# A change to a kernel

A Trainium2 kernel in raw Bass for eight cores. Each change is traced through the code before it is run; then its result is given, and at the end why.

## The inputs

From the reference program:

~~~python
D_MODEL = 1024
BATCH = 1
SEQ = 2048
DEPTH = 1
MIX_WIDTH = D_MODEL
HGRN_WIDTH = D_MODEL // 2
HGRN_EXPAND = 128
HGRN_HEADS = HGRN_WIDTH // HGRN_EXPAND
HGRN_DV = HGRN_WIDTH // HGRN_HEADS
HGRN_CHUNK = 64
FOX_WIDTH = MIX_WIDTH - HGRN_WIDTH
FOX_HEAD_DIM = 64
FOX_HEADS = FOX_WIDTH // FOX_HEAD_DIM
Q_BLOCK = 128
D_FF = 4 * D_MODEL
NORM_EPS = 1e-6
SPLIT_SIZES = (HGRN_WIDTH, HGRN_WIDTH, HGRN_WIDTH, HGRN_WIDTH,
               FOX_WIDTH, FOX_WIDTH, FOX_WIDTH, FOX_HEADS)
IN_COLS = sum(SPLIT_SIZES)
SPLIT_POINTS = tuple(int(v) for v in np.cumsum(SPLIT_SIZES)[:-1])
kernel_name = "hymba_hgrn2_fox_hybrid"
_drawn_inputs = setup_inputs
def setup_inputs(seed: int = 0) -> dict:
    key = jax.random.key(seed)
    ks = jax.random.split(key, 12)
    f32 = jnp.float32
    x = jax.random.normal(ks[0], (BATCH, SEQ, D_MODEL), f32)
    lower_bounds = 0.1 * jax.random.normal(ks[1], (DEPTH, HGRN_WIDTH), f32)
    norm1_w = 1.0 + 0.02 * jax.random.normal(ks[2], (DEPTH, D_MODEL), f32)
    w_in = jax.random.normal(ks[3], (DEPTH, D_MODEL, IN_COLS), f32) * D_MODEL ** -0.5
    fox_f_bias = jax.random.uniform(ks[4], (DEPTH, FOX_HEADS), f32, minval=0.0, maxval=3.0)
    q_norm_w = 1.0 + 0.02 * jax.random.normal(ks[5], (DEPTH, FOX_HEAD_DIM), f32)
    k_norm_w = 1.0 + 0.02 * jax.random.normal(ks[6], (DEPTH, FOX_HEAD_DIM), f32)
    hgrn_norm_w = 1.0 + 0.02 * jax.random.normal(ks[7], (DEPTH, HGRN_DV), f32)
    w_out = jax.random.normal(ks[8], (DEPTH, MIX_WIDTH, D_MODEL), f32) * MIX_WIDTH ** -0.5
    norm2_w = 1.0 + 0.02 * jax.random.normal(ks[9], (DEPTH, D_MODEL), f32)
    w_up = jax.random.normal(ks[10], (DEPTH, D_MODEL, D_FF), f32) * D_MODEL ** -0.5
    w_down = jax.random.normal(ks[11], (DEPTH, D_FF, D_MODEL), f32) * D_FF ** -0.5
    return {"x": x, "lower_bounds": lower_bounds, "norm1_w": norm1_w, "w_in": w_in,
            "fox_f_bias": fox_f_bias, "q_norm_w": q_norm_w, "k_norm_w": k_norm_w,
            "hgrn_norm_w": hgrn_norm_w, "w_out": w_out, "norm2_w": norm2_w,
            "w_up": w_up, "w_down": w_down}
def setup_inputs(seed=0):
    import zlib
    import numpy as np
    out = dict(_drawn_inputs(seed))
    spreads = {}
    factors = {'q_norm_w': 8.0, 'k_norm_w': 8.0, 'hgrn_norm_w': 6.681, 'norm2_w': 3.372}
    for name, (base, spread) in spreads.items():
        noise = np.random.default_rng([zlib.crc32(name.encode()), seed]).standard_normal(out[name].shape)
        drawn = base * np.exp(spread * noise) if base else spread * noise
        out[name] = __import__('jax').numpy.asarray(drawn.astype(out[name].dtype))
    for name, factor in factors.items():
        out[name] = (out[name] * factor).astype(out[name].dtype)
    return out
~~~

## The kernel

This version passes the check below. Parts that the changes do not touch are left out, as marked.

~~~python
from contextlib import ExitStack
import concourse.bass as bass
from concourse import mybir
F32 = mybir.dt.float32
F32R = mybir.dt.float32r
ALU = mybir.AluOpType
ACT = mybir.ActivationFunctionType
AX = mybir.AxisListType
CORES = 8
P = 128
BANK = 512
S = 2048
DM = 1024
DT = DM // P
TT = S // P
OWN = TT // CORES
EARLIER = TT - OWN
HH = 4
FH = 8
FD = 64
# ... lines 21 to 25 left out
LV = 7
LATE = 204 * 1024
HQ, HG, FQ, HF0, FK, FV, HI, HF, OUT0, OUT1 = range(10)
# ... lines 29 to 35 left out
PAIRS = DT // 2
POOL_PAIR = PAIRS - 2
SLOT = [g % 2 if g <= HF else (g + 1) % 2 if g <= OUT1 else (2, 1, 0)[(g - UP[0]) % 3] for g in range(GROUPS)]
BEFORE = [max((b for b in range(g) if SLOT[b] == SLOT[g]), default=None) for g in range(GROUPS)]
LAST = TT - 2
JOBS = [(g, n) for g in (HQ, HG, FQ, HF0, FK, FV) for n in range(OWN)] + [(g, n) for n in range(OWN, LAST) for g in (FK, FV)]
JOBS += [(g, n) for g in (FK, FV) for n in range(LAST, TT)] + [(HI, n) for n in range(OWN)]
TURNS = OWN
# ... lines 44 to 49 stand in the diff
PIECES = len(ROWS)
BOTH = PARTS
ROW_AT = [0, S - (BETWEEN + 1) * P]
SMALL = {"lb": BANK, "qk_w": 2 * FD, "hgrn_w": P, "f_bias": FH, "ff": DT * FH, "pad": FH * TT}
SMALL_AT = {name: sum(list(SMALL.values())[:i]) for i, name in enumerate(SMALL)}
# ... lines 55 to 79 left out
class Shared:
    def __init__(self, nc, ctx):
        def sb(name, shape, dt=F32):
            return ctx.enter_context(nc.sbuf_tensor(name, shape, dt))
        def sem(name):
            return ctx.enter_context(nc.semaphore(name))
# ... lines 86 to 94 left out
        self.ff = self.packed("ff").rearrange("p (d h) -> p d h", d=DT)
        self.pad = self.packed("pad")
        self.raw = sb("raw", [P, PAIRS, 2, BANK])
        self.w_hi = [sb(f"w_hi{k}", [P, DT, BANK], F32R) for k in range(2)]
        self.w_lo = [sb(f"w_lo{k}", [P, DT, BANK], F32R) for k in range(2)]
        self.rstd = sb("rstd", [P, TT])
# ... lines 101 to 104 left out
        self.banks = ctx.enter_context(nc.psum_tensor("banks", [P, 8, BANK], F32))
# ... lines 106 to 110 left out
        self.turn_stored, self.v_stored = ([sem(f"{n}_stored{k}") for k in range(2)] for n in ("turn", "v"))
    def packed(self, name):
        return self.small[:, SMALL_AT[name]:SMALL_AT[name] + SMALL[name]]
    def wait_used(self, eng, g):
# ... lines 115 to 118 left out
        elif g == HI:
            eng.wait_ge(self.i_ready, EARLIER)
# ... lines 121 to 129 left out
    def wait_lo(self, eng, g, k):
        if k == POOL_PAIR:
            eng.wait_ge(self.lo_pool, g + 1)
        else:
            eng.wait_ge(self.lo_dve, (PAIRS - 1) * g + (k if k < POOL_PAIR else k - 1) + 1)
def load_group(sp, c, weights, g, pairs=range(PAIRS)):
    for k in pairs:
        if g >= 1:
            c.wait_lo(sp, g - 1, k)
        sp.dma_start(c.raw[:, k], weights[SAME.get(g, g), :, 2 * k:2 * k + 2, :]).then_inc(c.raw_in[k], 16)
def cut_hi(nc, act, c, g, pairs=range(PAIRS)):
    for k in pairs:
        act.wait_ge(c.raw_in[k], 16 * (g + 1))
        if k == pairs[0] and BEFORE[g] is not None:
            c.wait_used(act, BEFORE[g])
        nc.scalar.copy(c.w_hi[SLOT[g]][:, 2 * k:2 * k + 2, :], c.raw[:, k]).then_inc(c.w_hi_done, 1)
def cut_lo(ops, c, g, k, done):
    ops.tensor_tensor(c.w_lo[SLOT[g]][:, 2 * k:2 * k + 2, :], c.raw[:, k], c.w_hi[SLOT[g]][:, 2 * k:2 * k + 2, :].bitcast(F32),
                      ALU.subtract).then_inc(done, 1)
def cut_lo_pool(nc, pool, c, g):
    pool.wait_ge(c.w_hi_done, PAIRS * g + POOL_PAIR + 1)
    cut_lo(nc.gpsimd, c, g, POOL_PAIR, c.lo_pool)
def cut_lo_dve(nc, dve, c, g, pairs=range(PAIRS)):
    for k in pairs:
        if k != POOL_PAIR:
            dve.wait_ge(c.w_hi_done, PAIRS * g + k + 1)
            cut_lo(nc.vector, c, g, k, c.lo_dve)
class Tiles:
    HALVES = (slice(0, DT // 2), slice(DT // 2, DT))
    ALL = slice(0, DT)
    def __init__(self, nc, ctx, arena, x):
        def sem(name):
            return ctx.enter_context(nc.semaphore("x_" + name))
        self.nc, self.x = nc, x
# ... lines 164 to 187 stand in the diff
    def cut_hi(self, act, c, m, half=None):
        ds, count = self.part(m, half)
        act.wait_ge(self.scaled_done, count)
        if 2 <= m < TT + 2:
            act.wait_ge(c.acc_ready, JOB[(FV, m - 2)] + 1)
        elif TT + 2 <= m < SECOND + 2:
            act.wait_ge(c.acc_ready, JOB[(HI, m - 2 - TT)] + 1)
        elif m >= SECOND + 2:
            act.wait_ge(c.i_ready, m - 2 - SECOND + 1)
        self.nc.scalar.copy(self.hi[:, m % 2, ds], self.raw[:, m % 2, ds]).then_inc(self.hi_done, 1)
    def cut_lo(self, dve, m, half=None):
        ds, count = self.part(m, half)
        dve.wait_ge(self.hi_done, count)
        self.nc.vector.tensor_tensor(self.lo[:, m % 2, ds], self.raw[:, m % 2, ds], self.hi[:, m % 2, ds].bitcast(F32),
                                     ALU.subtract).then_inc(self.lo_done, 1)
# ... lines 203 to 209 stand in the diff
                last = three_pass(self.nc, out, x_hi, x_lo, w_hi, w_lo, d == 0, d == DT - 1)
                continue
            if d % 2 == 0:
                pe.wait_ge(c.w_hi_done, PAIRS * g + d // 2 + 1)
            self.nc.tensor.matmul(out, x_hi, w_hi, start=d == 0, stop=False)
            self.nc.tensor.matmul(out, x_lo, w_hi, start=False, stop=False)
            if d % 2 == 1:
                c.wait_lo(pe, g, d // 2)
                for e in (d - 1, d):
                    last = self.nc.tensor.matmul(out, self.hi[:, m % 2, e, :], c.w_lo[SLOT[g]][:, e, :], start=False,
                                                 stop=e == DT - 1)
        return last
class WithinOwn:
    WIDTH = OWN * P
    FIRST, SECOND = range(4), range(4, LV + 1)
    def __init__(self, nc, c, ctx, arena, level_ps, small_ps, kdt):
        def sem(name):
            return ctx.enter_context(nc.semaphore("r_" + name))
# ... lines 228 to 236 left out
        (self.mask_step, self.blank, self.kept, self.turned, self.turn_out, self.lnf_done, self.b_done, self.eb_done, self.d_done, self.e_done,
         self.ql_done, self.k_done, self.kl_done, self.decay_done, self.a_ready, self.masked_done, self.a_done, self.kdt_ready,
         self.kdt_done, self.kv_ready, self.kv_done) = (sem(n) for n in (
# ... lines 240 to 277 left out
    def copy_turned(self, act, j):
        act.wait_ge(self.turned, j + 1)
        dst = (self.q, self.f)[j // OWN][:, :, OWN - 1 - j % OWN, :]
# ... lines 281 to 318 left out
    def dve_queries(self, dve, h, levels):
        for lvl in levels:
            if lvl < LV:
                dve.wait_ge(self.e_done, 8 * h + lvl + 1)
                dst, src, by = (self.halves(ap, lvl)[:, :, 1, :] for ap in (self.ql[:, lvl, :], self.flat(self.q, h), self.e[:, lvl, :]))
            else:
                dve.wait_ge(self.eb_done, h + 1)
                self.nc.vector.tensor_copy(self.c.decay[:, h:h + 1], self.eb[:, P - 1:P]).then_inc(self.decay_done, 1)
                dst, src, by = self.c.q_decayed[:, h, :], self.flat(self.q, h), self.eb[:]
# ... lines 328 to 340 left out
    def pool_keys(self, pool, h, levels):
        pool.wait_ge(self.k_done, h + 1)
        for lvl in levels:
            pool.wait_ge(self.e_done, 8 * h + lvl + 1)
            if lvl < LV:
                pool.wait_ge(self.a_ready, OWN * h)
                dst, src, by = (self.halves(ap, lvl)[:, :, 0, :] for ap in (self.kl[:, lvl, :], self.k[:], self.e[:, lvl, :]))
            else:
                pool.wait_ge(self.kdt_ready, h)
                dst, src, by = self.kd[:], self.k[:], self.e[:, LV, :]
            self.nc.gpsimd.tensor_tensor(dst, src, by, ALU.mult).then_inc(self.kl_done, 1)
# ... lines 352 to 368 left out
class HeadKeys:
# ... lines 370 to 373 left out
    def load_queries(self, sp, h):
        pair, dims = h // 2, slice(h % 2 * FD, (h % 2 + 1) * FD)
        src = self.q_in.rearrange("(part pair) p t -> pair p part t", part=2)[pair][dims]
        for half in range(2):
            sp.dma_start(self.q[half * FD:(half + 1) * FD].bitcast(F32), src).then_inc(self.q_loaded, 16)
    def load(self, sp, h, cols=slice(0, S)):
        pair, dims = h // 2, slice(h % 2 * FD, (h % 2 + 1) * FD)
        for part in range(2):
            sp.dma_start(self.kst[part * FD:(part + 1) * FD, cols].bitcast(F32),
                         self.k_in[part * FH // 2 + pair][dims, cols]).then_inc(self.kst_loaded, 16)
def first_pass(nc, c, ctx, block, tiles, arena, head_keys, inp, q_out, k_out, v_out, cum_out):
    def sb(name, shape, dt=F32):
        return arena.put("p_" + name, shape, dt)
    def sem(name):
        return ctx.enter_context(nc.semaphore("p_" + name))
    level_ps, small_ps = c.banks[:, 5:7].rearrange("p b (l t) -> p (b l) t", t=P), c.banks[:, 7]
    kdt = arena.late("p_kdt", [P, HH, P])
# ... lines 391 to 397 stand in the diff
    gate2 = sb("gate2", [P, 2, 2 * FH])
    gate, soft, sums_in, sums_ex = (sb(n, [P, FH, TT]) for n in ("gate", "soft", "sums_in", "sums_ex"))
    keep = sb("keep", [P, FH, TT])
    cb = sb("cb", [P, P])
    v_stage, cb_t = sb("v_stage", [P, 2, BANK]), sb("cb_t", [P, P])
    work, sig, normed, turned, qss, qrs = (arena.late("p_" + n, shape, dt) for n, shape, dt in (
        ("work", [P, BANK], F32), ("sig", [P, BANK], F32), ("normed", [P, 2, BANK], F32), ("turned", [P, 2, FH, P], F32R),
        ("qss", [P, FH], F32), ("qrs", [P, FH], F32)))
    ff_hi, ff_ready, lb_step, lb_act = (sem(n) for n in ("ff_hi", "ff_ready", "lb_step", "lb_act"))
    x_tok_in, x_squared, ss_step, rstd_done = (sem(n) for n in ("x_tok_in", "x_squared", "ss_step", "rstd_done"))
    squared, sig_done, f_sig, f_step, weighed, head_sums, head_rstd, normed_done, turn_hi = (sem(n) for n in (
        "squared_heads", "sig_done", "f_sig", "f_step", "weighed", "head_sums", "head_rstd", "normed_done", "turn_hi"))
    turn_ready, turn_out, g_step, gate_ready, gate_copied, gate_turned, gate_read, gate_split = (sem(n) for n in (
        "turn_ready", "turn_out", "g_step", "gate_ready", "gate_copied", "gate_turned", "gate_read", "gate_split"))
    gl_dve, gl_act, gl_pe = (sem(n) for n in ("gl_dve", "gl_act", "gl_pe"))
# ... lines 413 to 416 left out
    def part_of(n):
        h, part = divmod(n - OWN, 3)
        return (h, part) if h < HH else (None, None)
    @block.sync
    def _(sp):
# ... lines 422 to 426 left out
        def load_tokens(n):
            sp.wait_ge(x_squared, n)
            sp.dma_start(x_tok[:], inp["x_tok"][n]).then_inc(x_tok_in, 16)
        def store_v(n):
# ... lines 431 to 449 stand in the diff
        load_group(sp, c, inp["weights"], FK)
        load_group(sp, c, inp["weights"], FV)
        for r in range(TURNS):
            store_turn(r)
        tiles.load(sp, OWN + 1)
# ... lines 455 to 464 left out
        tiles.load(sp, TT)
        store_turn(TURNS + LAST - 1)
        tiles.load(sp, TT + 1)
        sp.wait_ge(within.a_done, OWN * HH)
        for k in range(2):
# ... lines 470 to 479 stand in the diff
        store_v(TT - 1)
        tiles.load(sp, SECOND)
        tiles.load(sp, SECOND + 1)
    @block.gpsimd
    def _(pool):
        def constants():
# ... lines 486 to 491 left out
            nc.gpsimd.memset(c.eps_fd[:], FD * EPS).then_inc(made, 1)
# ... lines 493 to 504 left out
        def token_rstd(n):
            pool.wait_ge(x_squared, n + 1)
            nc.gpsimd.tensor_tensor(ss[:, n:n + 1], ss[:, n:n + 1], c.eps_dm[:], ALU.add).then_inc(ss_step, 1)
            pool.wait_ge(ss_step, n + 1)
            nc.gpsimd.tensor_tensor(c.rstd[:, n:n + 1], ss[:, n:n + 1], c.neg_half[:, 0:1], ALU.pow).then_inc(rstd_done, 1)
        def rstd_of_heads(g, n):
# ... lines 511 to 513 left out
            nc.gpsimd.tensor_tensor(qrs[:], qss[:], c.eps_fd[:], ALU.add).then_inc(head_rstd, 1)
            pool.wait_ge(head_rstd, 3 * i + 1)
            nc.gpsimd.tensor_tensor(qrs[:], qrs[:], c.neg_half[:], ALU.pow).then_inc(head_rstd, 1)
# ... lines 517 to 528 stand in the diff
            cut_lo_pool(nc, pool, c, g)
        within.blank_keys(pool)
        for n in range(OWN):
            rstd_of_heads(FK, n)
        token_rstd(OWN)
        for n in range(OWN, TT):
            h, part = part_of(n)
# ... lines 536 to 545 left out
    def _(act):
        def square_x(n):
            act.wait_ge(x_tok_in, 16 * (n + 1))
            nc.scalar.activation(x_tok[:], x_tok[:], ACT.Square, accum_out=ss[:, n:n + 1]).then_inc(x_squared, 1)
        def square_heads(g, n):
# ... lines 551 to 557 stand in the diff
                act.wait_ge(c.turn_stored[r % 2], 16 * (r // 2))
            nc.scalar.copy(turned[:, r % 2, 0:PAIRS].rearrange("p g t -> p (g t)"), turn_ps[:, r % 2]).then_inc(turn_hi, 1)
# ... lines 560 to 566 stand in the diff
            act.wait_ge(gl_act, 1)
            nc.scalar.activation(soft[:], soft[:], ACT.Exp, scale=-1.0).then_inc(gl_act, 1)
# ... lines 569 to 601 stand in the diff
        for n in range(OWN):
            square_heads(FK, n)
            within.copy_turned(act, n)
        copy_turn(TURNS)
        within.copy_turned(act, OWN)
        tiles.cut_hi(act, c, OWN)
        within.copy_turned(act, OWN + 1)
        within.act_logs(act, 0)
        for n in range(OWN, TT):
            h, part = part_of(n)
            if n + 1 < TT:
                square_x(n + 1)
                tiles.cut_hi(act, c, n + 1)
            if part == 0:
                within.act_exponents(act, h, within.FIRST)
            elif part == 1:
# ... lines 618 to 637 stand in the diff
        def bank(g, n):
# ... lines 639 to 645 stand in the diff
        def output_gate(n):
            src = bank(HG, n)
            dve.wait_ge(sig_done, n + 1)
            nc.vector.scalar_tensor_tensor(c.g_own[:, n], src, c.rstd[:, n:n + 1], sig[:], ALU.mult, ALU.mult).then_inc(c.acc_free, 1)
            dve.wait_ge(c.acc_free, JOB[(HG, n)] + 1)
            by_head = c.g_own[:, n].rearrange("p (h e) -> p h e", h=HH)
            nc.vector.tensor_tensor(by_head, by_head, c.hgrn_w[:].unsqueeze(1).broadcast_to([P, HH, P]), ALU.mult).then_inc(g_step, 1)
        def forget(n):
            dst = within.f_tok[:, n]
            dve.wait_ge(f_sig, n + 1)
            nc.vector.tensor_tensor(dst, dst, c.one_less[:], ALU.mult).then_inc(c.acc_free, 1)
            dve.wait_ge(c.acc_free, JOB[(HF0, n)] + 1)
            nc.vector.tensor_tensor(dst, dst, c.lb[:], ALU.add).then_inc(f_step, 1)
        def inputs(n):
            nc.vector.tensor_scalar(c.v_own[:, n], bank(HI, n), c.rstd[:, n:n + 1], None, ALU.mult).then_inc(c.acc_free, 1)
        def weigh_heads(g, n):
            i, w = norm_index(g, n), int(g == FK)
            src = bank(g, n)
            dve.wait_ge(squared, i + 1)
            if i >= 2:
                dve.wait_ge(turn_ready, i - 1)
            nc.vector.tensor_tensor(heads(normed[:, i % 2]), heads(src), c.qk_w[:, w:w + 1, :].broadcast_to([P, FH, FD]),
                                    ALU.mult).then_inc(c.acc_free, 1)
            dve.wait_ge(head_rstd, 3 * i)
            nc.vector.tensor_reduce(qss[:], heads(work[:]), AX.X, ALU.add).then_inc(head_sums, 1)
        def norm_heads(g, n):
            i = norm_index(g, n)
            dve.wait_ge(c.acc_free, JOB[(g, n)] + 1)
# ... lines 674 to 676 left out
        def low_turn(r):
            dve.wait_ge(turn_hi, r + 1)
            high, low = (turned[:, r % 2, k * PAIRS:(k + 1) * PAIRS].rearrange("p g t -> p (g t)") for k in range(2))
            nc.vector.tensor_tensor(low, turn_ps[:, r % 2], high.bitcast(F32), ALU.subtract).then_inc(turn_out, 1)
        def value(n):
            src = bank(FV, n)
            if n >= 2:
                dve.wait_ge(c.v_stored[n % 2], 16 * (n // 2))
            nc.vector.tensor_scalar(v_stage[:, n % 2], src, c.rstd[:, n:n + 1], None, ALU.mult).then_inc(c.acc_free, 1)
        def gate_copy(n):
            dve.wait_ge(gate_ready, n + 1)
            if n >= 2:
                dve.wait_ge(gate_turned, n - 1)
            nc.vector.tensor_copy(gate_t[:, n % 2, :], misc[0:2 * FH, P:2 * P]).then_inc(gate_copied, 1)
        def gate_logits(n):
# ... lines 692 to 695 left out
            nc.vector.tensor_scalar(gate2[:, n % 2], misc[:, 2 * P:2 * P + 2 * FH], c.rstd[:, n:n + 1], None, ALU.mult).then_inc(gate_read, 1)
# ... lines 697 to 711 left out
        def gate_padded():
            dve.wait_ge(gl_pe, 1)
            nc.vector.tensor_tensor(cb[:], c.pad, misc[:, 0:P], ALU.subtract).then_inc(gl_dve, 1)
        def lower_bounds():
            dve.wait_ge(lb_act, 1)
            nc.vector.reciprocal(c.lb[:], c.one_less[:]).then_inc(lb_step, 1)
        def lower_bounds_left():
            dve.wait_ge(lb_step, 2)
            nc.vector.tensor_tensor(c.one_less[:], c.one_less[:], c.lb[:], ALU.mult).then_inc(lb_step, 1)
            dve.wait_ge(lb_step, 3)
            nc.vector.tensor_tensor(c.lb[:], c.one_less[:], c.one_less[:], ALU.subtract).then_inc(lb_step, 1)
            dve.wait_ge(lb_step, 4)
            nc.vector.tensor_scalar(c.one_less[:], c.lb[:], -1.0, 1.0, ALU.mult, ALU.add).then_inc(lb_step, 1)
            dve.wait_ge(lb_step, 5)
# ... lines 726 to 749 stand in the diff
        nc.vector.tensor_scalar(c.hgrn_w[:], c.hgrn_w[:], float(P) ** 0.5, None, ALU.mult).then_inc(c.dve_made, 1)
# ... lines 751 to 760 stand in the diff
        weigh_heads(FQ, 1)
        cut_lo_dve(nc, dve, c, FK, (0, 1))
        norm_heads(FQ, 1)
# ... lines 764 to 774 stand in the diff
        tiles.scale(dve, OWN)
        gate_logits(0)
        weigh_heads(FK, 0)
        norm_heads(FK, 0)
        gate_copy(1)
        weigh_heads(FK, 1)
        norm_heads(FK, 1)
        gate_logits(1)
        value(0)
        tiles.cut_lo(dve, OWN)
        low_turn(TURNS)
# ... lines 786 to 792 stand in the diff
            if part in (0, 1):
                within.dve_differences(dve, h, (within.FIRST, within.SECOND)[part])
            if n + 1 < TT:
                tiles.cut_lo(dve, n + 1)
            gate_logits(n)
# ... lines 798 to 826 stand in the diff
        within.dve_states(dve)
    @block.tensor
# ... lines 829 to 842 stand in the diff
                m = nc.tensor.matmul(misc[0:FH, P:2 * P], ff_cat[:, d, 0:FH], tiles.lo[:, n % 2, d, :], start=False, stop=d == DT - 1)
            m.then_inc(gate_ready, 1)
        def turn_gates(n):
            pe.wait_ge(gate_copied, n + 1)
            nc.tensor.transpose(misc[:, 2 * P:2 * P + 2 * FH], gate_t[:, n % 2, :], c.ident[0:2 * FH, 0:2 * FH]).then_inc(gate_turned, 1)
        def turn(r):
            pe.wait_ge(normed_done, r + 1)
            if r >= 2:
                pe.wait_ge(turn_out, r - 1)
            for pair in range(PAIRS):
                at = slice(pair * P, (pair + 1) * P)
                m = nc.tensor.transpose(turn_ps[:, r % 2, at], normed[:, r % 2, at], c.ident[:])
            m.then_inc(turn_ready, 1)
        def gate_products():
            pe.wait_ge(gl_dve, 5)
# ... lines 858 to 873 stand in the diff
        within.turn_tokens(pe, 0)
        job(FK, 1)
# ... lines 876 to 885 left out
        for n in range(OWN, LAST):
            h, part = part_of(n)
# ... lines 888 to 891 left out
            if part == 2:
                within.pe_levels(pe, h, 0)
                within.pe_key(pe, h)
            job(FV, n)
            if part == 2:
                within.pe_levels(pe, h, 1)
# ... lines 898 to 918 stand in the diff
STEPS = 2 * FH
MIXES = [[(t, d) for d in (4, 5, 6)] for t in (0, 1)] + [[(t, d) for d in range(4)] for t in (1, 0)] + [[(0, 7), (1, 7)]]
QUARTERS = [(t, k) for k in range(CW) for t in range(OWN)]
USES = [(kind, h, r) for h in range(FH - 1) for kind in ("score", "turn") for r in range(PIECES)]
USES += [("mix", 0, 0), ("score", FH - 1, 0), ("score", FH - 1, 1), ("mix", 0, 1)] + [("score", FH - 1, r) for r in range(2, PIECES)]
USES += [("turn", FH - 1, k) for k in range(4)] + [("mix", 0, 2)] + [("turn", FH - 1, k) for k in range(4, PIECES)]
USES += [("mix", 0, 3), ("mix", 0, 4)] + [("quarter", 0, j) for j in range(len(QUARTERS))]
USE = {use: i for i, use in enumerate(USES)}
def second_pass(nc, c, ctx, block, tiles, arena, head_keys, inp, v_in, cum_in, out):
    def sb(name, shape, dt=F32, over=None, skip=0):
        return arena.put("a_" + name, shape, dt, over=over and "a_" + over, skip=skip)
    def sem(name):
        return ctx.enter_context(nc.semaphore("a_" + name))
# ... lines 932 to 936 left out
    v_raw, vcat = sb("v_raw", [P, TT, 2, FD]), sb("vcat", [P, TT, 2, FD], F32R)
    cb = sb("cb", [P, 1, S])
    pt_hi, pt_lo = sb("pt_hi", [P, 2, BANK], F32R), sb("pt_lo", [P, 2, BANK], F32R)
# ... lines 940 to 955 left out
    acc = [c.banks[:, k] for k in range(2)]
    o_ps, e_ps, state_ps = (c.banks[:, k] for k in range(2, 5))
# ... lines 958 to 962 left out
        sem(n) for n in ("sig_done", "f_step", "f_done", "key_done", "ln_done", "lnf_hi_done", "lnf_lo_done", "e_ready",
                         "e_done", "kd_done", "state_done", "v_done"))
# ... lines 965 to 977 left out
    def turn_blocks(k):
        if k < BOTH:
            return [(qt, BETWEEN + 1 + 2 * k + j) for j in range(2) for qt in range(OWN)]
        return [(0, HT * (k - BOTH) + j) for j in range(HT)]
# ... lines 982 to 989 left out
    def _(sp):
# ... lines 991 to 1006 left out
        for s in range(EARLIER):
# ... lines 1008 to 1010 left out
            if s % 2 == 1:
                sp.wait_ge(s_ready, PIECES * (h + 1))
                head_keys.load(sp, h + 1)
                head_keys.load_queries(sp, h + 1)
                load_sums(h + 1)
                if h % 2 == 1:
# ... lines 1017 to 1023 stand in the diff
        sp.dma_start(w2[:], bcast(inp["norm2_w"], DM)).then_inc(w2_in, 16)
        for g in range(UP[0], GROUPS):
            load_group(sp, c, inp["weights"], g)
        for j, (t, k) in enumerate(QUARTERS):
# ... lines 1028 to 1031 left out
    def _(pool):
        def cut_values(h):
# ... lines 1034 to 1036 left out
            nc.gpsimd.tensor_copy(vcat[:, :, 0, :], v_raw[:, :, h % 2, :]).then_inc(v_hi, 1)
# ... lines 1038 to 1071 left out
    def _(act):
# ... lines 1073 to 1214 left out
    def _(dve):
# ... lines 1216 to 1225 left out
        def inputs(s):
            if s < EARLIER:
                dve.wait_ge(c.i_ready, s + 1)
                if s >= 2:
                    dve.wait_ge(state_done, s - 1)
                nc.vector.tensor_scalar(v[:, s % 2], acc[1][:], c.rstd[:, OWN + s:OWN + s + 1], None, ALU.mult).then_inc(v_done, 1)
        def score(h, *rs):
            for r in rs:
                qt, part = ROWS[r]
# ... lines 1235 to 1244 left out
                nc.vector.tensor_tensor_reduce(out=probabilities(qt, at, end), in0=ring("score", h, r)[:], in1=cb[:, 0, at:end],
                                               scale=1.0, scalar=start, op0=ALU.add, op1=ALU.min,
# ... lines 1247 to 1250 left out
                nc.vector.tensor_tensor(pt_lo[:, k % 2, :], ring("turn", h, k)[:], pt_hi[:, k % 2, :].bitcast(F32),
                                        ALU.subtract).then_inc(t_lo, 1)
        def finish(h):
# ... lines 1254 to 1256 left out
            two = o_ps[:, OWN * P:2 * OWN * P].rearrange("p (j part e) -> p j part e", part=2, e=FD)
            dst = c.fox[:, :, h * FD:(h + 1) * FD]
# ... lines 1259 to 1315 left out
        def hidden(b):
# ... lines 1317 to 1319 left out
            f_group, two = b // 2, slice(2 * (b % 2), 2 * (b % 2) + 2)
# ... lines 1321 to 1406 left out
    def _(pe):
        def half(g, s, i):
            if s < EARLIER:
# ... lines 1410 to 1413 left out
                ds = range(DT // 2) if i == 0 else range(DT // 2, DT)
# ... lines 1415 to 1445 left out
        def bank_free(use):
            if USE[use] >= ST_RING:
                kind, h, r = USES[USE[use] - ST_RING]
                pe.wait_ge({"score": scored, "turn": t_lo, "mix": mt_lo_done, "quarter": ht_lo_done}[kind], PIECES * h + r + 1)
        def scores(h, *rs):
            for r in rs:
                qt, part = ROWS[r]
# ... lines 1453 to 1457 left out
                bank = ring("score", h, r)
# ... lines 1459 to 1462 left out
                nc.tensor.matmul(bank[:], q[:, 1, mine], kst[:, at:end], start=False, stop=True).then_inc(s_ready, 1)
        def turn(h, *ks):
            for k in ks:
                bank_free(("turn", h, k))
                if k == 0:
                    pe.wait_ge(p_ready, 2 * h + 2)
                for i, (qt, key_tile) in enumerate(turn_blocks(k)):
                    m = nc.tensor.transpose(ring("turn", h, k)[:, i * P:(i + 1) * P],
                                            probabilities(qt, key_tile * P, (key_tile + 1) * P), c.ident[:])
                m.then_inc(t_ready, 1)
        def values(h, *ks):
            for k in ks:
                if k == 0:
# ... lines 1476 to 1488 stand in the diff
            for qt in range(OWN):
                m = nc.tensor.transpose(o_ps[:, (OWN + qt) * P:(OWN + qt + 1) * P], ot[:, qt * P:(qt + 1) * P], c.ident[:])
            m.then_inc(fold_ready, 1)
        def recurrence(i):
            t = OWN - 1 - i
            if i == 0:
                pe.wait_ge(e_done, EARLIER)
# ... lines 1496 to 1515 left out
        def project(t, k, *ds):
            g = OUT0 + k
            if ds[0] == HH:
                if k == 0:
                    pe.wait_ge(v_done if t else sig_done, EARLIER)
                else:
                    pe.wait_ge(mixed, HH * (OWN - t))
            for d in ds:
                pe.wait_ge(mt_lo_done, 1 + next(j for j, blocks in enumerate(MIXES) if (t, d) in blocks))
# ... lines 1525 to 1538 left out
        def up(f_group, hidden_tiles=range(HT), ds=range(DT)):
            g = UP[f_group]
            for k in hidden_tiles:
# ... lines 1542 to 1546 left out
                bank = up_ps[b % 4][:, (k % 2) * OWN * P:(k % 2 + 1) * OWN * P]
                for d in ds:
                    if k == hidden_tiles[0]:
                        c.wait_lo(pe, g, d // 2)
                    nc.tensor.matmul(bank, c.w_hi[SLOT[g]][:, d, hid], ht_hi[:, d, :], start=d == 0 and k % 2 == 0, stop=False,
                                     skip_group_check=True)
                    nc.tensor.matmul(bank, c.w_hi[SLOT[g]][:, d, hid], ht_lo[:, d, :], start=False, stop=False, skip_group_check=True)
                    m = nc.tensor.matmul(bank, c.w_lo[SLOT[g]][:, d, hid], ht_hi[:, d, :], start=False, stop=d == DT - 1,
                                         skip_group_check=True)
# ... lines 1556 to 1678 left out
        tiles = Tiles(nc, ctx, arena, inp["x_t"])
# ... lines 1680 to 1701 left out
def kernel(x, lower_bounds, norm1_w, w_in, fox_f_bias, q_norm_w, k_norm_w, hgrn_norm_w, w_out, norm2_w, w_up, w_down):
# ... lines 1703 to 1730 left out
    inp = {name: nc.dram_tensor("in_" + name, a.shape, mybir.dt.from_np(a.dtype), kind="ExternalInput").ap()
# ... lines 1732 to 1737 left out
~~~

## The check

Each version is built for the chip and then run in the instruction-level simulator with its race detector on. The run must end, and the outputs must be finite and agree with the reference within bounds. A version can fail by a data race, a semaphore race, a deadlock, NaN or inf, wrong values, a read of memory that it has not written, or a refusal by the build. The simulator fills memory that was never written with NaN and refuses most reads of bytes that still belong to an earlier tile.

## Change 1, to the kernel above

~~~diff
--- before.py
+++ after.py
@@ -44,6 +44,9 @@
 SECOND = TT + OWN
 BETWEEN = CORES - 1
 JOB = {job: j for j, job in enumerate(JOBS)}
+FIRST_BANK = {HQ: 0, HG: 2, FQ: 5, HF0: 0, FK: 5, FV: 0, HI: 0}
+ACC = [FIRST_BANK[g] + n if n < OWN else (n - LAST if n >= LAST else int(g == FV)) for g, n in JOBS]
+LEFT = [max((i for i in range(j) if ACC[i] == ACC[j]), default=None) for j in range(len(JOBS))]
 PARTS = S // BANK
 PLACE = [0, BETWEEN + 1, *range(1, BETWEEN + 1), *range(BETWEEN + 2, TT)]
 ROWS = [(0, part) for part in range(PARTS)] + [(1, part) for part in range(PARTS // 2, PARTS)]
@@ -164,24 +167,23 @@
         self.raw = arena.put("x_raw", [P, 2, DT, P])
         self.hi, self.lo = arena.put("x_hi", [P, 2, DT, P], F32R), arena.put("x_lo", [P, 2, DT, P], F32R)
         self.w1 = arena.put("x_w1", [P, DT])
-        self.first_in, self.x_in = ([sem(f"{n}{k}") for k in range(2)] for n in ("first_in", "in"))
+        self.first_in, self.x_in = ([sem(f"{n}{k}") for k in range(count)] for n, count in (("first_in", 2 * OWN), ("in", 2)))
         self.w1_in, self.w1_ready, self.scaled_done, self.hi_done, self.lo_done = (
             sem(n) for n in ("w1_in", "w1_ready", "scaled", "hi_done", "lo_done"))
-    def load_first(self, sp, half):
+    def load_first(self, sp, m, half):
         ds = self.HALVES[half]
-        sp.dma_start(self.raw[:, 0, ds], self.x[0][:, ds]).then_inc(self.first_in[half], 16)
+        sp.dma_start(self.raw[:, m, ds], self.x[m][:, ds]).then_inc(self.first_in[OWN * half + m], 16)
     def load(self, sp, m):
-        if m >= 2:
-            sp.wait_ge(self.lo_done, m)
+        sp.wait_ge(self.lo_done, m + 1)
         sp.dma_start(self.raw[:, m % 2], self.x[m % TT]).then_inc(self.x_in[m % 2], 16)
     def part(self, m, half):
-        return (self.ALL, m + 2) if half is None else (self.HALVES[half], half + 1)
+        return (self.ALL, m + 1 + OWN) if half is None else (self.HALVES[half], OWN * half + m + 1)
     def scale(self, dve, m, half=None):
         ds, _ = self.part(m, half)
-        if m == 0:
-            dve.wait_ge(self.first_in[half], 16)
+        if m < OWN:
+            dve.wait_ge(self.first_in[OWN * half + m], 16)
         else:
-            dve.wait_ge(self.x_in[m % 2], 16 * ((m + 1) // 2))
+            dve.wait_ge(self.x_in[m % 2], 16 * (m // 2))
         self.nc.vector.tensor_tensor(self.raw[:, m % 2, ds], self.raw[:, m % 2, ds],
                                      self.w1[:, ds].unsqueeze(2).broadcast_to([P, ds.stop - ds.start, P]),
                                      ALU.mult).then_inc(self.scaled_done, 1)
@@ -203,7 +205,7 @@
     def product(self, pe, c, out, g, m, first_use, ds=range(DT)):
         for d in ds:
             if d in (ds[0], DT // 2):
-                pe.wait_ge(self.lo_done, 1 if m == 0 and d < DT // 2 else m + 2)
+                pe.wait_ge(self.lo_done, m + 1 if m < OWN and d < DT // 2 else m + 1 + OWN)
             x_hi, x_lo = self.hi[:, m % 2, d, :], self.lo[:, m % 2, d, :]
             w_hi, w_lo = c.w_hi[SLOT[g]][:, d, :], c.w_lo[SLOT[g]][:, d, :]
             if not first_use:
@@ -391,7 +393,7 @@
     within = WithinOwn(nc, c, ctx, arena, level_ps, small_ps, kdt)
     x_tok, ss = sb("x_tok", [P, DM]), sb("ss", [P, TT])
     ff_cat = sb("ff_cat", [P, DT, 2 * FH], F32R)
-    acc = c.banks[:, 0:2]
+    acc = [c.banks[:, bank] for bank in ACC]
     turn_ps = c.banks[:, 2:4]
     misc = c.banks[:, 4]
     gate_t = sb("gate_t", [2 * FH, 2, P])
@@ -431,19 +433,19 @@
             sp.wait_ge(c.acc_free, JOB[(FV, n)] + 1)
             sp.dma_start(v_out[PLACE[n]], v_stage[:, n % 2]).then_inc(c.v_stored[n % 2], 16)
         sp.dma_start(tiles.w1[:], inp["norm1_w"]).then_inc(tiles.w1_in, 16)
-        tiles.load_first(sp, 0)
+        tiles.load_first(sp, 0, 0)
         load_group(sp, c, inp["weights"], HQ, (0,))
-        tiles.load_first(sp, 1)
-        load_group(sp, c, inp["weights"], HQ, (1, 2))
-        tiles.load(sp, 1)
-        load_group(sp, c, inp["weights"], HQ, (3,))
-        load_group(sp, c, inp["weights"], HG, (0, 1))
+        tiles.load_first(sp, 1, 0)
+        load_group(sp, c, inp["weights"], HQ, (1,))
+        tiles.load_first(sp, 0, 1)
+        tiles.load_first(sp, 1, 1)
+        load_group(sp, c, inp["weights"], HQ, (2, 3))
+        load_group(sp, c, inp["weights"], HG)
+        load_group(sp, c, inp["weights"], FQ, (0, 1))
         load_tokens(0)
-        load_group(sp, c, inp["weights"], HG, (2, 3))
+        load_group(sp, c, inp["weights"], FQ, (2, 3))
         load_tokens(1)
-        load_group(sp, c, inp["weights"], FQ, (0, 1))
         sp.dma_start(c.small[:], inp["small"]).then_inc(c.small_in, 16)
-        load_group(sp, c, inp["weights"], FQ, (2, 3))
         load_group(sp, c, inp["weights"], HF0)
         tiles.load(sp, OWN)
         load_tokens(OWN)
@@ -470,10 +472,11 @@
             sp.wait_ge(c.turn_stored[k], 16 * ((TURNS + TT - 2) // 2))
         head_keys.load(sp, 0, slice(0, S - 2 * P))
         head_keys.load_queries(sp, 0)
+        load_group(sp, c, inp["weights"], HF, (0, 1))
         store_turn(TURNS + LAST)
-        load_group(sp, c, inp["weights"], HF, (0, 1))
+        load_group(sp, c, inp["weights"], HF, (2,))
         store_v(LAST)
-        load_group(sp, c, inp["weights"], HF, (2, 3))
+        load_group(sp, c, inp["weights"], HF, (3,))
         store_turn(TURNS + TT - 1)
         sp.wait_ge(gl_act, 4)
         sp.dma_start(cum_out, cb_t[:]).then_inc(c.cum_stored, 16)
@@ -517,12 +520,11 @@
             pool.wait_ge(head_rstd, 3 * i + 2)
             nc.gpsimd.tensor_tensor(qrs[:], qrs[:], c.rstd[:, n:n + 1].broadcast_to([P, FH]), ALU.mult).then_inc(head_rstd, 1)
         constants()
-        cut_lo_pool(nc, pool, c, HQ)
-        token_rstd(0)
-        cut_lo_pool(nc, pool, c, HG)
-        token_rstd(1)
-        for g in (FQ, HF0):
+        for g in (HQ, HG, FQ):
             cut_lo_pool(nc, pool, c, g)
+        for n in range(OWN):
+            token_rstd(n)
+        cut_lo_pool(nc, pool, c, HF0)
         for n in range(OWN):
             rstd_of_heads(FQ, n)
         for g in (FK, FV):
@@ -551,7 +553,7 @@
             act.wait_ge(rstd_done, n + 1)
             act.wait_ge(c.acc_ready, JOB[(g, n)] + 1)
             act.wait_ge(head_sums, norm_index(g, n))
-            nc.scalar.activation(work[:], acc[:, JOB[(g, n)] % 2, :], ACT.Square, scale=c.rstd[:, n:n + 1]).then_inc(squared, 1)
+            nc.scalar.activation(work[:], acc[JOB[(g, n)]], ACT.Square, scale=c.rstd[:, n:n + 1]).then_inc(squared, 1)
         def copy_turn(r):
             act.wait_ge(turn_ready, r + 1)
             if r >= 2:
@@ -560,7 +562,7 @@
         def sigmoid(g, n, dst, done, count):
             act.wait_ge(rstd_done, n + 1)
             act.wait_ge(c.acc_ready, JOB[(g, n)] + 1)
-            nc.scalar.activation(dst, acc[:, JOB[(g, n)] % 2, :], ACT.Sigmoid, scale=c.rstd[:, n:n + 1]).then_inc(done, 1)
+            nc.scalar.activation(dst, acc[JOB[(g, n)]], ACT.Sigmoid, scale=c.rstd[:, n:n + 1]).then_inc(done, 1)
         def log_sigmoid():
             act.wait_ge(gl_dve, 1)
             nc.scalar.activation(soft[:], gate[:], ACT.Abs).then_inc(gl_act, 1)
@@ -569,33 +571,33 @@
             act.wait_ge(gl_act, 2)
             nc.scalar.activation(soft[:], soft[:], ACT.Ln, bias=1.0).then_inc(gl_act, 1)
         def lower_bounds():
+            act.wait_ge(c.small_in, 16)
             act.wait_ge(lb_step, 1)
             nc.scalar.activation(c.one_less[:], c.one_less[:], ACT.Exp).then_inc(lb_act, 1)
         tiles.cut_hi(act, c, 0, 0)
-        cut_hi(nc, act, c, HQ, (0, 1))
+        cut_hi(nc, act, c, HQ, (0,))
+        tiles.cut_hi(act, c, 1, 0)
+        cut_hi(nc, act, c, HQ, (1,))
         tiles.cut_hi(act, c, 0, 1)
-        cut_hi(nc, act, c, HQ, (2,))
-        cut_hi(nc, act, c, HQ, (3,))
-        tiles.cut_hi(act, c, 1)
-        cut_hi(nc, act, c, HG, (0, 1))
+        tiles.cut_hi(act, c, 1, 1)
+        cut_hi(nc, act, c, HQ, (2, 3))
+        cut_hi(nc, act, c, HG)
+        cut_hi(nc, act, c, FQ)
         square_x(0)
-        cut_hi(nc, act, c, HG, (2, 3))
         square_x(1)
-        cut_hi(nc, act, c, FQ, (0, 1))
         sigmoid(HG, 0, sig[:], sig_done, 0)
-        cut_hi(nc, act, c, FQ, (2, 3))
         act.wait_ge(g_step, 1)
         sigmoid(HG, 1, sig[:], sig_done, 1)
-        lower_bounds()
-        act.wait_ge(c.small_in, 16)
-        nc.scalar.copy(ff_cat[:, :, 0:FH], c.ff).then_inc(ff_hi, 1)
         cut_hi(nc, act, c, HF0)
         square_heads(FQ, 0)
         square_heads(FQ, 1)
-        cut_hi(nc, act, c, FK)
+        cut_hi(nc, act, c, FK, (0, 1))
+        lower_bounds()
+        nc.scalar.copy(ff_cat[:, :, 0:FH], c.ff).then_inc(ff_hi, 1)
+        cut_hi(nc, act, c, FK, (2, 3))
+        copy_turn(0)
         square_x(OWN)
         sigmoid(HF0, 0, within.f_tok[:, 0], f_sig, 0)
-        copy_turn(0)
         sigmoid(HF0, 1, within.f_tok[:, 1], f_sig, 1)
         cut_hi(nc, act, c, FV)
         copy_turn(1)
@@ -618,20 +620,22 @@
                 within.act_exponents(act, h, within.SECOND)
                 within.act_decay(act, h)
             square_heads(FK, n)
+            if n == TT - 1:
+                cut_hi(nc, act, c, HI, (0, 1))
             copy_turn(TURNS + n - 1)
             if part == 2:
                 within.act_key(act, h)
             if part == 2 and h + 1 < HH:
                 within.act_logs(act, h + 1)
-        cut_hi(nc, act, c, HI, (0, 1))
+        cut_hi(nc, act, c, HI, (2, 3))
         log_sigmoid()
-        cut_hi(nc, act, c, HI, (2, 3))
         tiles.cut_hi(act, c, TT)
         copy_turn(TURNS + TT - 1)
+        tiles.cut_hi(act, c, TT + 1)
+        cut_hi(nc, act, c, HF, (0, 1))
         act.wait_ge(gl_pe, 2)
         nc.scalar.copy(cb_t[:], misc[:, P:2 * P]).then_inc(gl_act, 1)
-        tiles.cut_hi(act, c, TT + 1)
-        cut_hi(nc, act, c, HF)
+        cut_hi(nc, act, c, HF, (2, 3))
         tiles.cut_hi(act, c, SECOND)
     @block.vector
     def _(dve):
@@ -639,7 +643,7 @@
             j = JOB[(g, n)]
             dve.wait_ge(rstd_done, n + 1)
             dve.wait_ge(c.acc_ready, j + 1)
-            return acc[:, j % 2, :]
+            return acc[j]
         def recurrence_query(n):
             nc.vector.tensor_scalar(within.q_tok[:, n], bank(HQ, n), c.rstd[:, n:n + 1], float(P) ** -0.5, ALU.mult,
                                     ALU.mult).then_inc(c.acc_free, 1)
@@ -726,24 +730,23 @@
         dve.wait_ge(tiles.w1_in, 16)
         nc.vector.tensor_scalar(tiles.w1[:], tiles.w1[:], float(DM) ** 0.5, None, ALU.mult).then_inc(tiles.w1_ready, 1)
         dve.wait_ge(tiles.w1_ready, 1)
-        tiles.scale(dve, 0, 0)
-        tiles.cut_lo(dve, 0, 0)
-        cut_lo_dve(nc, dve, c, HQ, (0,))
-        tiles.scale(dve, 0, 1)
-        cut_lo_dve(nc, dve, c, HQ, (1,))
-        tiles.cut_lo(dve, 0, 1)
-        tiles.scale(dve, 1)
+        for n in range(OWN):
+            tiles.scale(dve, n, 0)
+            tiles.cut_lo(dve, n, 0)
+            cut_lo_dve(nc, dve, c, HQ, (n,))
+        for n in range(OWN):
+            tiles.scale(dve, n, 1)
+        for n in range(OWN):
+            tiles.cut_lo(dve, n, 1)
         cut_lo_dve(nc, dve, c, HQ, (3,))
-        tiles.cut_lo(dve, 1)
-        cut_lo_dve(nc, dve, c, HG, (0, 1))
+        cut_lo_dve(nc, dve, c, HG)
+        cut_lo_dve(nc, dve, c, FQ)
         recurrence_query(0)
-        cut_lo_dve(nc, dve, c, HG, (3,))
         recurrence_query(1)
         dve.wait_ge(c.pool_made, 13)
         for dst, src in ((c.ident_r, c.ident), (c.later_r, c.later), (c.beyond_r, c.beyond)):
             nc.vector.tensor_copy(dst[:], src[:]).then_inc(c.dve_made, 1)
         nc.vector.tensor_tensor(c.upto_r[:], c.ones[:], c.later[:], ALU.subtract).then_inc(c.dve_made, 1)
-        cut_lo_dve(nc, dve, c, FQ, (0, 1))
         dve.wait_ge(c.small_in, 16)
         nc.vector.tensor_scalar(c.qk_w[:, 0, :], c.qk_w[:, 0, :], -1.0, None, ALU.mult).then_inc(c.dve_made, 1)
         nc.vector.tensor_scalar(c.qk_w[:, 1, :], c.qk_w[:, 1, :], float(FD) ** 0.5, None, ALU.mult).then_inc(c.dve_made, 1)
@@ -751,10 +754,7 @@
         nc.vector.tensor_tensor(c.one_less[:], c.lb[:], c.lb[:], ALU.subtract).then_inc(lb_step, 1)
         dve.wait_ge(c.dve_made, 7)
         output_gate(0)
-        cut_lo_dve(nc, dve, c, FQ, (3,))
-        lower_bounds()
         output_gate(1)
-        lower_bounds_left()
         cut_lo_dve(nc, dve, c, HF0)
         weigh_heads(FQ, 0)
         norm_heads(FQ, 0)
@@ -764,11 +764,13 @@
         cut_lo_dve(nc, dve, c, FK, (3,))
         dve.wait_ge(ff_hi, 1)
         nc.vector.tensor_tensor(ff_cat[:, :, FH:2 * FH], c.ff, ff_cat[:, :, 0:FH].bitcast(F32), ALU.subtract).then_inc(ff_ready, 1)
+        lower_bounds()
+        low_turn(0)
+        lower_bounds_left()
         forget(0)
         forget(1)
-        low_turn(0)
+        cut_lo_dve(nc, dve, c, FV, (0, 1))
         within.blanks(dve)
-        cut_lo_dve(nc, dve, c, FV, (0, 1))
         low_turn(1)
         cut_lo_dve(nc, dve, c, FV, (3,))
         gate_copy(0)
@@ -786,7 +788,8 @@
         value(1)
         for n in range(OWN, TT):
             h, part = part_of(n)
-            gate_copy(n)
+            if n < TT - 1:
+                gate_copy(n)
             tiles.scale(dve, n + 1)
             if part == 0:
                 within.dve_sums(dve, h)
@@ -798,29 +801,32 @@
             if n == TT - 1:
                 gate_biased()
             weigh_heads(FK, n)
+            if n == LAST:
+                gate_copy(TT - 1)
             if part in (0, 1):
                 within.dve_queries(dve, h, (within.FIRST, within.SECOND)[part])
             if part == 2:
                 within.dve_within(dve, h, 0)
             elif n >= OWN + 3 and (n - OWN) % 3 == 0 and (n - OWN) // 3 <= HH:
                 within.dve_within(dve, (n - OWN) // 3 - 1, 1)
+            if n == TT - 1:
+                cut_lo_dve(nc, dve, c, HI, (0, 1))
             norm_heads(FK, n)
             low_turn(TURNS + n - 1)
             if n < LAST:
                 value(n)
-        cut_lo_dve(nc, dve, c, HI, (0, 1))
+        cut_lo_dve(nc, dve, c, HI, (3,))
+        value(LAST)
         gate_sums()
-        value(LAST)
-        cut_lo_dve(nc, dve, c, HI, (3,))
         tiles.cut_lo(dve, TT)
+        low_turn(TURNS + TT - 1)
         tiles.scale(dve, TT + 1)
-        low_turn(TURNS + TT - 1)
-        gate_padded()
         value(TT - 1)
         tiles.cut_lo(dve, TT + 1)
+        gate_padded()
+        inputs(0)
+        cut_lo_dve(nc, dve, c, HF, (0, 1))
         tiles.scale(dve, SECOND)
-        cut_lo_dve(nc, dve, c, HF, (0, 1))
-        inputs(0)
         cut_lo_dve(nc, dve, c, HF, (3,))
         tiles.cut_lo(dve, SECOND)
         inputs(1)
@@ -829,14 +835,14 @@
     def _(pe):
         def job(g, n, ds=range(DT)):
             j = JOB[(g, n)]
-            if ds[0] == 0 and j >= 2:
-                pe.wait_ge(c.acc_free, j - 1)
-            m = tiles.product(pe, c, acc[:, j % 2, :], g, n + TT if g == HI else n, n == 0, ds)
+            if ds[0] == 0 and LEFT[j] is not None:
+                pe.wait_ge(c.acc_free, LEFT[j] + 1)
+            m = tiles.product(pe, c, acc[j], g, n + TT if g == HI else n, n == 0, ds)
             if ds[-1] == DT - 1:
                 m.then_inc(c.acc_ready, 1)
         def gates(n):
             pe.wait_ge(ff_ready, 1)
-            pe.wait_ge(tiles.lo_done, n + 2)
+            pe.wait_ge(tiles.lo_done, n + 1 + OWN)
             pe.wait_ge(gate_read, n)
             for d in range(DT):
                 nc.tensor.matmul(misc[0:2 * FH, P:2 * P], ff_cat[:, d, :], tiles.hi[:, n % 2, d, :], start=d == 0, stop=False)
@@ -858,16 +864,13 @@
             pe.wait_ge(gate_read, TT)
             nc.tensor.matmul(misc[:, 0:P], c.later[:], gate[:].rearrange("p h n -> p (h n)"), start=True, stop=False)
             nc.tensor.matmul(misc[:, 0:P], c.ones[:], sums_ex[:].rearrange("p h n -> p (h n)"), start=False, stop=True).then_inc(gl_pe, 1)
-        job(HQ, 0)
-        pe.wait_ge(c.pool_made, 13)
-        job(HQ, 1)
-        for g in (HG, FQ):
-            for n in range(OWN):
-                job(g, n)
-        job(HF0, 0)
-        job(HF0, 1, range(DT // 2))
-        turn(0)
-        job(HF0, 1, range(DT // 2, DT))
+        for g in (HQ, HG, FQ, HF0):
+            for k in range(PAIRS):
+                for n in range(OWN):
+                    job(g, n, range(2 * k, 2 * k + 2))
+                if (g, k) == (HF0, PAIRS - 2):
+                    pe.wait_ge(c.pool_made, 13)
+                    turn(0)
         job(FK, 0)
         turn(1)
         gates(0)
@@ -898,21 +901,21 @@
         for n in range(LAST, TT):
             gates(n)
             job(FK, n, range(DT // 2))
+            turn(TURNS + n - 1)
+            job(FK, n, range(DT // 2, DT))
             turn_gates(n)
-            job(FK, n, range(DT // 2, DT))
-            turn(TURNS + n - 1)
         job(FV, LAST)
         job(FV, TT - 1, range(DT // 2))
         turn(TURNS + TT - 1)
-        gate_products()
         job(FV, TT - 1, range(DT // 2, DT))
         job(HI, 0, range(DT // 2))
+        gate_products()
+        job(HI, 0, range(DT // 2, DT))
         pe.wait_ge(gl_dve, 6)
         nc.tensor.transpose(misc[:, P:2 * P], cb[:], c.ident[:]).then_inc(gl_pe, 1)
-        job(HI, 0, range(DT // 2, DT))
         job(HI, 1)
         pe.wait_ge(c.acc_free, len(JOBS) - 1)
-        tiles.product(pe, c, acc[:, 0, :], HF, SECOND, True, range(DT // 2))
+        tiles.product(pe, c, c.banks[:, 0], HF, SECOND, True, range(DT // 2))
         pe.wait_ge(c.acc_free, len(JOBS))
         within.pe_states(pe)
 ST_RING = 3
@@ -1017,7 +1020,7 @@
                     load_values((h + 1) // 2)
             if s == 3:
                 load_group(sp, c, inp["weights"], OUT0)
-        sp.wait_ge(tiles.lo_done, SECOND + EARLIER + 1)
+        sp.wait_ge(tiles.lo_done, SECOND + EARLIER + OWN)
         sp.dma_start(x[:], inp["x_tok"][0:OWN].rearrange("t p d -> p t d")).then_inc(x_in, 16)
         load_group(sp, c, inp["weights"], OUT1)
         sp.wait_ge(v_cut, FH)
@@ -1476,13 +1479,18 @@
                     pe.wait_ge(v_cut, h + 1)
                     pe.wait_ge(fin, h)
                 pe.wait_ge(t_lo, PIECES * h + k + 1)
-                blocks, width = turn_blocks(k), OWN * P if k < BOTH else P
-                for j in range(BANK // width):
-                    key_tile = blocks[j * width // P][1]
-                    for part in (pt_hi, pt_lo):
-                        m = nc.tensor.matmul(o_ps[:, 0:width], vcat[:, key_tile].rearrange("p two e -> p (two e)"),
-                                             part[:, k % 2, j * width:(j + 1) * width], start=k == 0 and j == 0 and part is pt_hi,
-                                             stop=False, skip_group_check=True)
+                blocks = turn_blocks(k)
+                if k < BOTH:
+                    for j in range(2):
+                        for part in (pt_hi, pt_lo):
+                            m = nc.tensor.matmul(o_ps[:, 0:OWN * P], vcat[:, blocks[OWN * j][1]].rearrange("p two e -> p (two e)"),
+                                                 part[:, k % 2, j * OWN * P:(j + 1) * OWN * P],
+                                                 start=k == 0 and j == 0 and part is pt_hi, stop=False, skip_group_check=True)
+                else:
+                    for j, (_, key_tile) in enumerate(blocks):
+                        for part, half in ((pt_hi, 0), (pt_lo, 0), (pt_hi, 1)):
+                            m = nc.tensor.matmul(o_ps[0:FD, 0:P], vcat[:, key_tile, half, :], part[:, k % 2, j * P:(j + 1) * P],
+                                                 start=False, stop=False, skip_group_check=True)
                 m.then_inc(pv_done, 1)
         def fold(h):
             pe.wait_ge(o_copied, h + 1)
~~~

### Trace

1. The hunks, in order.
- New `FIRST_BANK`, `ACC`, `LEFT`: a PSUM bank and a bank predecessor per job.
- `Tiles`: four `first_in` semaphores; halves of tiles 0 and 1 loaded apart; counts for scaled/hi/lo become m+1+OWN; `x_in` thresholds 16*(m//2).
- `product`: new `lo_done` threshold.
- `acc` becomes a list of bank views.
- sync: reordered first loads, HF loads around `store_turn(16)` and `store_v(14)`.
- gpsimd: HQ, HG, FQ cuts before `token_rstd`.
- scalar: reordered cuts, `lower_bounds`, `copy_turn(0)`, HI and HF cuts.
- vector: same areas; `gate_copy(15)` moves to n=14; tail reordered.
- tensor: own jobs interleaved by pairs; tail reordered.
- second pass: `lo_done` wait; `values` writes 64 partitions for k >= BOTH.

2. Bank numbers. JOBS is HQ 0-1, HG 2-3, FQ 4-5, HF0 6-7, FK 8-9, FV 10-11, then FK/FV alternating for n=2..13 (12..35), FK14, FK15, FV14, FV15 (36..39), HI 40-41. Banks are 0,1 | 2,3 | 5,6 | 0,1 | 5,6 | 0,1, then 0 for FK and 1 for FV, then 0,1,0,1, then 0,1. LEFT: 6→0, 8→4, 10→6, 12→10, 13→11, 36→34, 37→35, 38→36, 40→38, 41→39.

3. `pe.wait_ge(c.acc_free, LEFT[j] + 1)` counts releases, so do they follow job order? The vector queue issues `recurrence_query` 0,1, `output_gate` 0,1, `weigh_heads(FQ)` 0,1, `forget` 0,1, `weigh_heads(FK)` 0,1, `value` 0,1, then FK n and FV n; at the end FK14, FK15, `value(14)`, `value(15)`, `inputs` 0,1. This matches JOBS. Where the scalar engine also reads the bank, the release waits for `squared`, `sig_done` or `f_sig` first. A release therefore covers both readers.

4. Do `turn_ps` banks 2,3 meet HG? `turn(0)` waits `normed_done` 1; `norm_heads(FQ, 0)` waits `acc_free` 5, which covers releases 3 and 4 of HG. Closed. `ident` is covered by `pool_made` 13 directly before `turn(0)`.

5. Do banks 5,6, which are also `level_ps`, meet the within-block work? FQ and FK own jobs use them. `job(FK, 2)` waits `acc_free` 11, past release 10 of FK1, so anything PE issues after that job is ordered. The printed `pe_levels` calls come at part 2, n=4 at the earliest. The destination of `within.turn_tokens(pe, 0)`, between FK0 and FK1, is in left-out lines, as are lines 876 to 885. `small_ps` is bank 7, so a conflict is not shown.

6. Tile counts. Vector issues scale/lo for (0,0), (1,0), then scale (0,1), (1,1), then lo (0,1), (1,1). `part` gives 1, 2, 3, 4. Scalar cuts hi in the same order. Tile 2 gives 5, tile 15 gives 18, tile 18 gives 21. `load(2)` waits `lo_done` 3, both halves of tile 0; `load(3)` waits 4. `x_in[0]` for m=2 is 16, `x_in[1]` for m=3 is 16, m=4 is 32: tile 1 no longer uses `x_in[1]`, so this agrees. The later wait SECOND+EARLIER+OWN equals the count of the last tile, (SECOND+EARLIER-1)+1+OWN.

7. Paired jobs. For k=0, `job(HQ, 0, range(0,2))` waits `lo_done` 1 and the weight cuts of pair 0; `job(HQ, 1, ...)` waits 2 and reuses pair 0, already awaited by PE. At k=2 the waits are 3 and 4. `start=d == 0` clears one bank per the zero-region rule on the Trainium skill's PSUM page, and n=0 and n=1 stand in different banks, so the two open groups do not clear each other. The last pair increments `acc_ready` for n=0, then n=1.

8. Startup deadlock? FQ's high cut must wait for HQ's use of slot 0; the HQ jobs need only HQ cuts, which scalar, vector and gpsimd issue earlier. `token_rstd(0)` follows FQ's Pool cut at `w_hi_done` 11. `load_tokens(1)` waits `x_squared` 1; `square_x(0)` needs FQ loads already issued. HF0 cuts follow `output_gate(1)`, which needs only HG and `small_in`. `turn(0)` stops PE inside HF0 until `norm_heads(FQ, 0)`; that needs FQ products and HF0 cuts, not HF0 results. Scalar reaches `copy_turn(0)` after FK cuts; FK raw loads wait for HF0 low cuts only. No cycle.

9. Lower bounds: `lb_step` 1 precedes the Exp, `lb_act` 1 precedes the reciprocal, and `lower_bounds_left` ends before `forget(0)` with its steps awaited up to 5 in the printed part. `ff_hi` comes before vector's wait in both queues: scalar issues it after FK (0,1), and vector's earlier FK (3) cut needs scalar's later FK (2,3), which needs nothing of `ff_ready`.

10. `gate_copy(15)` at n=14. It needs `gate_ready` 16, from `gates(15)`, which needs `lo_done` 18 and `gate_read` 15. `cut_lo(15)` and `gate_logits(14)` both stand earlier in vector's n=14 trip. `gate_logits(14)` needs `turn_gates(14)`, now behind `turn(15)`, which needs `normed_done` 16, made at n=13. Next, `gate_logits(15)` needs `turn_gates(15)` behind `turn(16)`, needing `normed_done` 17 from the end of n=14. Progress holds. Bank 4 is also safe: `gates(15)` waits for `gate_read` 15.

11. Tail. HI (0,1) is cut after `square_heads(FK, 15)`, whose wait is `acc_ready` 38, the end of slot 0's FK use. The HF (0,1) loads need those low cuts and precede `store_turn(16)`; vector's cuts do not need that store. `copy_turn(17)` wants `turn_stored[1]` 128, from r=1..15: eight stores, done. PE's HI0 first half needs `value(14)` (39) and `lo_done` 19. `gate_products` wants `gl_dve` 5, from `gate_sums` after `value(14)`. `gate_padded` then waits `gl_pe` 1; PE finishes HI0 and waits `gl_dve` 6. Before `gate_padded` vector needs tile 17's high cut, which needs `acc_ready` 40 only. Scalar cuts HF (0,1), then waits `gl_pe` 2; `load(SECOND)` follows `gl_act` 4, and vector's `scale(SECOND)` comes after all of these. No ring of waits.

12. `values`. PIECES is 6, BOTH is 4. For k=4,5 the blocks are key tiles 0..7 of query tile 0, as each holds BANK/P = 4 blocks if HT is 4 (its definition is left out). Previously partitions 0..63 took v_hi and 64..127 took v_lo. Now hi·hi, hi·lo and lo·hi land on 0..63, and `two` in `finish` has both parts to add; only lo·lo is lost, which is negligible. Bits of columns 0..127 were set by k=0, so `start=False` adds. Operands: 64-column F32R weights contracting over 128 partitions, output at partition 0 within one bank. `m` is the last matmul, so PE's program-order completion makes its `pv_done` sound.

13. Weighing. The riskiest access is FK0/FK1 in banks 5,6 beside `level_ps`; printed order closes it from `job(FK, 2)` on through `pe.wait_ge(c.acc_free, LEFT[j] + 1)`, with the left-out PE lines as the residue. Hidden readers of `lo_done` in the second pass are a smaller residue. The printed lines show no fault, so a pass is expected.

Verdict before the run: it passes the check (chance of passing: 79 in 100).

### Result

The version passed the check. It also gave the right result on a Trainium2 chip.

## Why change 1 passed

A near version deadlocked:

~~~text
DeadlockException: Deadlock detected!
simulate(): machine quiescent with 35 timeline(s) still parked — deadlock:
  core 0 I-1147: parked on SemWait { wait: SyncWait { sync_type: semaphore, id: 104, ant_name: Some("w_hi_done"), wait_mode: sem_ge_imm, wait_value: Some(12), wait_reg: None }, receive_overhead_ns: 7 }
  core 0 I-117: parked on SemWait { wait: SyncWait { sync_type: semaphore, id: 105, ant_name: Some("lo_pool"), wait_mode: sem_ge_imm, wait_value: Some(2), wait_reg: None }, receive_overhead_ns: 0 }
[cut]
~~~

From that version to this one:

~~~diff
--- before.py
+++ after.py
@@ -521,10 +521,9 @@
             nc.gpsimd.tensor_tensor(qrs[:], qrs[:], c.rstd[:, n:n + 1].broadcast_to([P, FH]), ALU.mult).then_inc(head_rstd, 1)
         constants()
-        cut_lo_pool(nc, pool, c, HQ)
-        token_rstd(0)
-        cut_lo_pool(nc, pool, c, HG)
-        token_rstd(1)
-        for g in (FQ, HF0):
+        for g in (HQ, HG, FQ):
             cut_lo_pool(nc, pool, c, g)
+        for n in range(OWN):
+            token_rstd(n)
+        cut_lo_pool(nc, pool, c, HF0)
         for n in range(OWN):
             rstd_of_heads(FQ, n)
~~~

The easiest place to break is the startup queue order. Scalar now issues `cut_hi(nc, act, c, FQ)` before `square_x(0)`. Its cut of FQ pair 2 waits `raw_in[2]` at 48. `load_group` issues that load only after `c.wait_lo(sp, g - 1, k)`, which is `lo_pool` 2, the Pool cut of HG. That cut must therefore not stand behind `token_rstd(0)`, whose first line waits `x_squared` 1.

`for g in (HQ, HG, FQ):` now puts three Pool cuts before any `token_rstd`. HG's cut frees the FQ load, scalar passes FQ, `square_x` runs, and only then does Pool need `x_squared`. HF0 may follow, since scalar cuts it after both squares.

The near version kept `token_rstd(0)` between HQ's and HG's cuts: Pool waits `x_squared` 1, scalar waits `raw_in[2]`, and the FQ load waits `lo_pool` 2. The message shows that last wait (I-117, likely sync or PE). `w_hi_done` 12 is FQ pair 3, 4*2+3+1 (I-1147, likely vector's `cut_lo_dve`). The kernel before the change had `square_x(0)` after `cut_hi(nc, act, c, HG, (0, 1))`, ahead of FQ. The rule comes from the code: each queue takes its waits in order.

The trace in hindsight. The forecast was right. Step 8 decided it, but only in part: it placed `token_rstd(0)` after FQ's Pool cut, yet never followed the FQ load's wait for `lo_pool` 2. False in step 8: "which needs only HG and `small_in`"; `output_gate(1)` also waits `rstd_done` 2, `sig_done` 2 and `dve_made` 7. Also "the HQ jobs need only HQ cuts"; `product` waits `lo_done` 1 to 4 too. "FK raw loads wait for HF0 low cuts only" is false as well: on the sync queue they also stand behind `tiles.load(sp, OWN)`, which waits `lo_done` 3, and `load_tokens(OWN)`, which waits `x_squared` 2. False in step 11: "needs `acc_ready` 40 only"; tile 17's high cut also waits `scaled_done` 20. None of these closes a cycle. Step 5 rested on left-out PE lines and step 12 on the unprinted `HT`; the simulator and chip passes support both outcomes.

To carry over. When squares or other scalar work move behind a later weight group's cuts, follow that group's load back through `wait_lo` to the low cut it needs, and check that this cut does not sit behind a wait for the moved work on its own queue.
